# A change to a kernel

A Trainium2 kernel in raw Bass. Each change is traced through the code before it is run; then its result is given, and at the end why.

## The inputs

From the reference program:

~~~python
D_MODEL = 1024
BATCH = 1
SEQ = 128
DEPTH = 2
DEC_BATCH = 1
DEC_SEQ = 512
PAST_LEN = 128
GRID_W = 64
HEAD_DIM = 64
N_BRANCH = 4
BRANCH_DIM = D_MODEL // N_BRANCH
NA_HEADS = BRANCH_DIM // HEAD_DIM
NA_WIN_H = 8
NA_WIN_W = 16
NA_QCOLS = 16
NA_KCOLS = 32
SWA_Q_HEADS = BRANCH_DIM // HEAD_DIM
SWA_KV_HEADS = 2
SWA_WINDOW = 128
SWA_BLOCK = 128
FNET_GROUPS = 4
FNET_GROUP_DIM = BRANCH_DIM // FNET_GROUPS
DIFF_HEADS = 4
DIFF_V_DIM = BRANCH_DIM // DIFF_HEADS
DIFF_QK_DIM = DIFF_V_DIM // 2
D_FF = ((-(-8 * D_MODEL // 3)) + 255) // 256 * 256
Q_BLOCK = 128
ROPE_BASE = 10000.0
NORM_EPS = 1e-6
NEG_INF = -1e30
NA_W = NA_HEADS * HEAD_DIM
SWA_QW = SWA_Q_HEADS * HEAD_DIM
SWA_KW = SWA_KV_HEADS * HEAD_DIM
FNET_W = FNET_GROUPS * FNET_GROUP_DIM
DIFF_QKW = DIFF_HEADS * 2 * DIFF_QK_DIM
DIFF_VW = DIFF_HEADS * DIFF_V_DIM
SPLIT_SIZES = (NA_W, NA_W, NA_W, SWA_QW, SWA_KW, SWA_KW, FNET_W, DIFF_QKW, DIFF_QKW, DIFF_VW)
kernel_name = "hybrid_flow_prefix_step"
~~~

The reference program's inputs, by name, type and shape:

~~~text
x_prompt: float32 [1, 128, 1024]
x_sample: float32 [1, 512, 1024]
cache_na_kv: float32 [1, 2, 2, 128, 4, 64]
cache_swa_kv: float32 [1, 2, 2, 128, 2, 64]
cache_diff_kv: float32 [1, 2, 2, 128, 4, 64]
c: float32 [1, 1024]
c_ctx: float32 [1024]
norm1_g: float32 [2, 1024]
norm2_g: float32 [2, 1024]
ada_w: float32 [2, 1024, 6144]
ada_b: float32 [2, 6144]
w_in: float32 [2, 1024, 2304]
na_rpb: float32 [2, 4, 15, 31]
swa_sink: float32 [2, 4]
diff_lambda: float32 [2, 4, 32]
diff_subln_g: float32 [2, 64]
w_branch: float32 [2, 4, 256, 1024]
w_gate: float32 [2, 1024, 4096]
b_gate: float32 [2, 4096]
w_o: float32 [2, 1024, 1024]
w_ffn_in: float32 [2, 1024, 5632]
w_ffn_out: float32 [2, 2816, 1024]
final_norm_g: float32 [1024]
~~~

## The kernel

This version passes the check below. Parts that the changes do not touch are left out, as marked.

~~~python
from contextlib import ExitStack
import math
import numpy as np
import concourse.bass as bass
from concourse import mybir
F32 = mybir.dt.float32
F32R = mybir.dt.float32r
ALU = mybir.AluOpType
ACT = mybir.ActivationFunctionType
AX = mybir.AxisListType
P = 128
DM = 1024
KD = DM // P
NCTX, NLAT = 128, 512
T = NCTX + NLAT
TH = T // 2
TILES = T // P
L = 2
DFF = 2816
HD = 64
GRID_W = 64
PAST = 128
KEYS = NLAT + PAST
EPS = 1e-6
SC_HEAD = HD ** -0.5
LOWEST = -3.0e38
SC_DIFF = 32 ** -0.5
NA_Q, SWA_Q, DIFF_Q, NA_K, DIFF_K, SWA_K = 0, 2, 4, 6, 8, 10
IN_A, IN_B = 10, 8
QK = IN_A + 1
V_NA, V_SWA, V_DIFF = 0, 256, 384
NBR = 4
FA, FB = 12, 10
N_GATE = KD * NBR
SLOTS = (IN_A + IN_B, N_GATE, KD, 2 * FA, KD, 2 * FB, KD)
SLOT0 = [sum(SLOTS[:i]) for i in range(8)]
CHUNKS = (IN_A + IN_B, 2 * N_GATE, KD, 2 * FA, KD, 2 * FB, KD)
D0 = [sum(CHUNKS[:i]) // 2 for i in range(8)]
UNITS = (KD, KD + 2, KD, KD, FA, KD, FB)
PER_SLOT = SLOT0[7] // 2
PER_DR = D0[7]
W_IN, GATE, W_O, FF_A, OUT_A, FF_B, OUT_B = range(7)
ADA_A, ADA_B = 0, 48
AG_E, AG_L = 2, 4
ROUNDS = 2 * (AG_E + AG_L)
MODS_LATE, MODS_EARLY = 768, 832
def groups_in(l):
    return (0, 1, 2) if l == 0 else (1, 2)
NV_TM = IN_B - 1
NS = NLAT // 2 + 1
PAIRS = [("na", t, c) for t in (None, 0, 1, 2, 3) for c in range(2)] + \
        [("swa", t, c) for t in (None, 0, 1, 2, 3) for c in range(2)] + \
        [("df", t, h) for t in (None, 0, 1, 2, 3) for h in range(4)]
NP = len(PAIRS)
F_OF = [sum(1 if k == "df" else 2 for k, _, _ in PAIRS[:p]) for p in range(NP + 1)]
NF = F_OF[NP]
BRANCH_ORDER = (2, 0, 1, 3)
STEPS = KD + 2
TURN_NA, TURN_SWA, TURN_DF = 11, 21, NP
def step_order():
    first = NBR * KD - KD
    jobs = [[(n, k) for k in range(STEPS)] for n in range(N_GATE)]
    order = [step for n in range(first) for step in jobs[n]]
    order += jobs[first][:KD] + jobs[first + 1][:KD] + jobs[first][KD:] + jobs[first + 1][KD:]
    return order + [step for n in range(first + 2, N_GATE) for step in jobs[n]]
def fill_plan():
    order, at, fill = step_order(), 0, {}
    def take(p, place, n):
        nonlocal at
        fill[p, place] = order[at:at + n]
        at += n
# ... lines 72 to 87 left out
FILL = fill_plan()
def gates_in(p, place):
    return [n for n, k in FILL.get((p, place), ()) if k == KD - 1]
def ups_in(p, place):
    return [n for n, k in FILL.get((p, place), ()) if k == STEPS - 1]
def ups_of(p):
    return [n for place in "axbz" for n in ups_in(p, place)]
def starts_in(p):
    return [n for place in "faxbz" for n, k in FILL.get((p, place), ()) if k == 0]
def job(n):
    b, kd = BRANCH_ORDER[n // KD], n % KD
    return b, kd, NBR * kd + b
def span_of(kind, t):
    if t is None:
        return 0, 0
    if kind != "swa":
        return 0, 4
    lo, hi = max(0, t - 1), min(3, t + 1)
    return lo, hi - lo + 1
V_N1, V_N2, V_ADAB, V_BG, V_SINK, V_SUBG, V_LAM, V_LI, NV = 0, 8, 16, 64, 96, 100, 101, 229, 231
C_ID, C_ONE, C_RS, C_RD, C_CB, C_SB, C_C1, C_S1, NCC = [i * P for i in range(9)]
def build(nc, xT, ada, adb, win, wgu, wo, wff, wfa, wfb, vec, cond, fgv, cst, rope, dft, bias, ckT, cvt,
          yT, okT, ovt):
    with ExitStack() as ctx:
        def sem(name):
            return ctx.enter_context(nc.semaphore(name))
        def at(off, name, shape, dt=F32):
            return nc.alloc_sbuf_tensor_at(name, shape, dt, offset=off)
        where = 16512
        def room(size):
            nonlocal where
            where += -(-size // 32) * 32
            return where - -(-size // 32) * 32
        TB = 4 * T
# ... lines 122 to 127 left out
        H = at(b_, "H", [P, 2, KD, T], F32R)
        adae = at(b_, "adae", [P, 2 * AG_E, 4, KD * P])
        V = at(c_, "V", [P, TILES, 640])
        G = at(c_, "G", [P, 2, FA, T], F32R)
        BR = at(e_, "BR", [P, 2, 4, T], F32R)
# ... lines 133 to 139 left out
        prob, sp = at(prob_, "prob", [P, 2, KEYS + 1]), at(sp_, "sp", [P, 2, KEYS + 1])
        cv, bt = at(cv_, "cv", [P, 640]), at(bt_, "bt", [P, 2, KEYS])
        sm = at(prob_, "sm", [P, 4, KD * P])
        smc, smc3, smh = at(c_, "smc", [P, 3, KD * P]), at(pts_, "smc3", [P, 1, KD * P]), at(b_, "smh", [P, 4, KD * P])
        o_ = room(TILES * 256 * 4)
        otm, FU = at(o_, "otm", [P, TILES, 256]), at(o_, "FU", [P, TILES, 256])
        grow = at(room(KD * P * 4), "grow", [P, KD * P])
        tmp = at(room(4 * TB), "tmp", [P, 4, T])
        wst = at(room(2 * FA * P * 4), "wst", [P, 2, FA * P])
        wr = at(room(4 * FA * P * 4), "wr", [P, 2, 2, FA * P], F32R)
        con = at(room(NCC * 4), "con", [P, NCC])
        cds = at(room(KD * 32 * 4), "cds", [P, KD, 32])
        vc = at(room(NV * 4), "vc", [P, NV])
        cd = at(room(KD * 2 * 4), "cd", [P, KD, 2])
        fg = at(room(KD * 4), "fg", [P, KD])
        mod = at(room(48 * 2 * 4), "mod", [P, 48, 2])
        am = at(room(2 * KD * 2 * 4), "am", [P, 2, KD, 2])
        st = at(room(96 * 4), "st", [P, 96])
        assert where <= 229344, where
        nm, rs, rv = st[:, 0:4], st[:, 4:8], st[:, 64:72]
        lam2, neglam, c1 = st[:, 12:14], st[:, 14:15], st[:, 16:18]
        epst = st[:, 18:19]
        rt = st[:, 72:72 + TILES]
        ssq, srt = st[:, 20:40], st[:, 40:60]
        sel = st[:, 80:82]
        xs = nc.dram_tensor("xs", (P, KD, T), F32, kind="Internal").ap()
        lp = [ctx.enter_context(nc.psum_tensor(f"lp{i}", [P, 2, 512], F32)) for i in range(2)]
        ss = [ctx.enter_context(nc.psum_tensor(f"ss{i}", [P, 2, 512], F32)) for i in range(2)]
        sflat = [t[:, :, :].rearrange("p a b -> p (a b)") for t in ss]
        def halves(ap):
            return ap.rearrange("p (h t) -> p h t", h=2)
        ld_x, ld_c, ld_v, ld_cd, ld_r, ld_f = [sem(n) for n in ("ld_x", "ld_c", "ld_v", "ld_cd", "ld_r", "ld_f")]
# ... lines 172 to 175 left out
        grow_out, group_turned = sem("grow_out"), sem("group_turned")
# ... lines 177 to 201 left out
        mods, mod_out = sem("mods"), sem("mod_out")
# ... lines 203 to 210 left out
        SPLITS = (KD, KD, KD, FA, FB)
        SP0 = [sum(SPLITS[:i]) for i in range(6)]
        PER_SPL = SP0[5]
        PER_VF = 1 + KD // 2 + KD
        S_H1, S_MG, S_H2, S_GA, S_GB = range(5)
        HI0, PER_HI = {S_MG: 0, S_GA: KD, S_GB: KD + FA}, KD + FA + FB
        PER_BR = 2 * NBR
        N_DF = sum(1 for k, _, _ in PAIRS if k == "df")
        def odd_h(l, k):
            return l * PER_VF + (k + 1) // 2
        def gate0(l):
            return 1 + l * PER_DR + D0[GATE]
        NHALF = KEYS // 2
        FOUR_AT = 12
        def four_rows(p):
            kind, t, _ = PAIRS[p]
            return kind == "df" and t is not None
        def first_score(p):
            kind, t, c = PAIRS[p]
            return NLAT - NHALF if four_rows(p) else NLAT - span_of(kind, t)[1] * P
        def combs(l, p):
            return l * N_DF + p - (NP - N_DF) + 1
        def behind(l, stage, j, s):
            last = SLOTS[stage] // 2 - 1
            if not isinstance(j, int) or j < last:
                return l, stage, j + 1, s
            return (l, stage + 1, 0, s) if stage < OUT_B else (l + 1, W_IN, 0, s) if l + 1 < L else None
        ident, ones = con[:, C_ID:C_ID + P], con[:, C_ONE:C_ONE + P]
        class Own:
            def __init__(self, eng, s):
                self.eng, self.s, self.n = eng, s, 0
            def mark(self, ins):
                self.n += 1
                ins.then_inc(self.s, 1)
            def wait(self):
                self.eng.wait_ge(self.s, self.n)
            def step(self, ins):
                self.mark(ins)
                self.wait()
        M_BR = 2
        def merged(i, k):
            return BR[:, i, k, :] if k < M_BR else H[:, i, k, :]
        def turn_at(l, c):
            if l and c == 2:
                return 0
            i = c // 4 - 1
            return groups_in(l)[i] if c % 4 == 0 and 0 <= i < len(groups_in(l)) else None
        def rounds_late(l):
            return 2 * AG_E + l * ROUNDS
        def rounds_next(l):
            return rounds_late(l) + 2 * AG_L
        TURNS = [(c, C_RS) for c in (SWA_Q, SWA_Q + 1, SWA_K)] + [(c, C_RD) for c in (DIFF_Q, DIFF_Q + 1, DIFF_K, DIFF_K + 1)]
        block = ctx.enter_context(nc.Block())
        @block.sync
        def _(sy):
# ... lines 266 to 271 left out
            def weight(l, stage, src, j, s, skip=0):
                n = l * PER_SLOT + SLOT0[stage] // 2 + j
                sy.wait_ge(w_lo[s], 1 + n)
                sy.dma_start(wst[:, s, 0:UNITS[stage] * P], src[l, 2 * j + s + skip]).then_inc(ld_w[s], 16)
            def job_weight(l, n):
                s = n % 2
                sy.wait_ge(w_lo[s], 1 + l * PER_SLOT + SLOT0[GATE] // 2 + n // 2)
                sy.dma_start(wst[:, s, 0:UNITS[GATE] * P], wgu[l, job(n)[2]]).then_inc(ld_w[s], 16)
            def quad(l, first, r, n):
                sy.wait_ge(ada_round, n)
                sy.dma_start(sm[:], adb[l, bass.ds(first + 4 * r, 4)].rearrange("c p k -> p c k")).then_inc(ld_m, 16)
# ... lines 283 to 300 left out
            for l in range(L):
# ... lines 302 to 374 left out
                for stage, src in ((OUT_A, wfa), (FF_B, wff), (OUT_B, wfb)):
# ... lines 376 to 388 left out
                    if stage == OUT_A and l + 1 < L:
                        sy.wait_ge(mod_out, AG_L * (l + 1))
                        sy.dma_start(vc[:], vec[l + 1]).then_inc(ld_v, 16)
                if l + 1 < L:
                    for s in range(2):
# ... lines 394 to 406 left out
        def _(pe):
            def product(out, w, act, k, first, last):
                for i, (wi, ai) in enumerate(((0, 0), (0, 1), (1, 0))):
                    for h in range(2):
                        mm = pe.matmul(out[:, h, 0:TH], w[wi], act[:, ai, k, h * TH:(h + 1) * TH],
                                       start=first and i == 0, stop=last and i == 2)
                return mm
            def weight_unit(s, n):
                return [wr[:, s, i, n * P:(n + 1) * P] for i in range(2)]
            def chunk(l, stage, j, s, act, kk, ready=None, halfway=None):
                pe.wait_ge(drained[s], 1 + l * PER_DR + D0[stage] + j)
                for n, k in enumerate(kk):
                    if halfway is not None and n == len(kk) // 2:
                        halfway()
                    if ready is not None:
                        pe.wait_ge(split, l * PER_SPL + SP0[ready] + n + 1)
                    mm = product(lp[s], weight_unit(s, n), BR if stage == W_O and k < M_BR else act, k, n == 0, n == len(kk) - 1)
                mm.then_inc(lin[s], 1)
            def first_pair(l, stage, ready):
                for s in range(2):
                    weights(l, stage, 0, s)
                    pe.wait_ge(drained[s], 1 + l * PER_DR + D0[stage])
                both = 5
                for k, s in [(k, s) for k in range(both) for s in range(2)] + [(k, s) for s in range(2) for k in range(both, KD)]:
                    if s == 0:
                        pe.wait_ge(split, l * PER_SPL + SP0[ready] + k + 1)
                    mm = product(lp[s], weight_unit(s, k), H, k, k == 0, k == KD - 1)
                    if k == KD - 1:
                        mm.then_inc(lin[s], 1)
            def weights(l, stage, j, s):
                pe.wait_ge(w_lo[s], 1 + l * PER_SLOT + SLOT0[stage] // 2 + j + 1)
            def fill(l, p, place):
                for n, k in FILL.get((p, place), ()):
                    s = n % 2
                    if k < KD:
# ... lines 442 to 445 left out
                        if k == KD - 1:
                            mm.then_inc(lin[0], 1)
                    else:
                        if k == KD:
                            pe.wait_ge(drained[1], gate0(l) + n)
                            pe.wait_ge(br_lo, l * PER_BR + 2 * (n // KD) + 2)
                        mm = product(lp[1], weight_unit(s, k), BR, 2 * (n // KD % 2) + k - KD, k == KD, k == STEPS - 1)
                        if k == STEPS - 1:
                            mm.then_inc(lin[1], 1)
            def modulate(rows, units, q):
                for h in range(2):
                    for j in range(4):
                        mm = pe.matmul(rows[32 * j:32 * j + 32, h, :], cds[:, 4 * q + j, :],
                                       units[j][:, h * 512:(h + 1) * 512], start=(q == 0), stop=(q == 1))
                mm.then_inc(ada_round, 1)
            def turn_group(n, col):
                pe.wait_ge(grow_out, n)
                for c in range(KD):
                    mm = pe.matmul(sflat[1][:, col + 2 * c:col + 2 * c + 2], grow[:, c * P:(c + 1) * P], sel,
                                   start=True, stop=True)
                mm.then_inc(group_turned, 1)
            def norm_sum(n):
                pe.wait_ge(ld_c, 16)
                pe.wait_ge(sqs, n)
                for t in range(TILES):
                    mm = pe.matmul(ss[0][:, 0, t:t + 1], sqacc[:, t * P:(t + 1) * P], ones[:, 0:1], start=True, stop=True)
                mm.then_inc(nsum, 1)
            def norm_spread(n):
                for t in range(TILES):
                    pe.wait_ge(diag, n * TILES + t + 1)
                    mm = pe.matmul(sflat[0][:, t * P:(t + 1) * P], ones, rstd[:, t * P:(t + 1) * P], start=True, stop=True)
                mm.then_inc(nbc, 1)
            def unit(p, u):
                kind, t, c = PAIRS[p]
                if kind == "na":
                    return NA_Q + c, NA_K + c, 64 * u, 64, c
                if kind == "swa":
                    return SWA_Q + c, SWA_K, 64 * u, 64, 2
                return DIFF_Q + c // 2, DIFF_K + c // 2, (c % 2) * 64 + 32 * u, 32, 3 + c // 2
            def scores(l, p):
# ... lines 486 to 498 left out
                if four_rows(p):
# ... lines 500 to 505 left out
                    for u in range(2):
                        _, _, r, m, _ = unit(p, u)
                        r = (r + HD) % P
                        pe.matmul(sflat[u][:, NLAT:NLAT + NHALF], qk[r:r + m, NA_Q + c // 2, q0:q0 + P],
                                  qk[r:r + m, NA_K + c // 2, 0:NHALF], start=True, stop=True).then_inc(s_ready, 1)
                    return
                if n:
# ... lines 513 to 523 left out
            def turn_probs(l, p):
                kind, t, c = PAIRS[p]
                _, n = span_of(kind, t)
                for u in range(F_OF[p + 1] - F_OF[p]):
                    if kind == "df":
                        pe.wait_ge(s_comb, combs(l, p))
                    else:
                        pe.wait_ge(s_exp, 2 * (l * NP + p) + u + 1)
                    for j in range(4 - n, 5):
                        mm = pe.transpose(sflat[u][:, j * P:(j + 1) * P], prob[:, u, j * P:(j + 1) * P], ident)
                    mm.then_inc(t_done, 1)
            def values(l, p):
                kind, t, c = PAIRS[p]
                lo, n = span_of(kind, t)
                for u in range(F_OF[p + 1] - F_OF[p]):
# ... lines 539 to 545 left out
                    for j in range(4 - n, 5):
                        val = V[:, 0, v0:v0 + HD] if t is None else \
                            cv[:, v0:v0 + HD] if j == 4 else V[:, 1 + lo + j - (4 - n), v0:v0 + HD]
                        mm = pe.matmul(sflat[f % 2][:, KEYS:KEYS + HD], pts[:, f % 2, j * P:(j + 1) * P], val,
                                       start=(j == 4 - n), stop=(j == 4))
                    mm.then_inc(pv_done, 1)
            def turn_branch(l, p):
                for c in range(2):
                    for t in range(TILES):
                        mm = pe.transpose(sflat[c][:, t * P:(t + 1) * P], otm[:, t, c * P:(c + 1) * P], ident)
                    mm.then_inc(bt_done, 1)
            quads = [0, 0]
            def four(t):
                return [t[:, j, :] for j in range(4)]
            def quad_in(i, parts=1):
                quads[i] += parts
                pe.wait_ge((ld_m, ld_m2)[i], 16 * quads[i])
            pe.wait_ge(cond_wide, 1)
            for l in range(L):
                if l == 0:
                    for g in range(AG_E):
                        for q in range(2):
                            pe.wait_ge(ld_a[2 * g + q], 16)
                            modulate(lp[g], four(adae[:, 2 * g + q]), q)
                        if g == 0:
                            norm_sum(KD)
                            norm_spread(0)
                            turn_group(1, MODS_EARLY)
                    turn_group(2, MODS_EARLY + 2 * KD)
                else:
                    pe.wait_ge(mods, 2 * l + 1)
                    quad_in(0)
                    modulate(ss[1], four(sm), 0)
                    norm_sum(l * 2 * KD + KD)
                    quad_in(1)
# ... lines 581 to 583 left out
                for c in range(IN_A + IN_B):
                    s = c % 2
                    g = turn_at(l, c)
                    def turn_late():
                        if AG_L * l + g:
                            pe.wait_ge(mod_out, AG_L * l + g)
                        if c > IN_A + 1:
                            pe.wait_ge(v_out, l * NV_TM + c - 1 - IN_A)
                        turn_group(late + g + 1, MODS_LATE + 2 * KD * g)
                    if c == 0:
                        first_pair(l, W_IN, S_H1)
                    elif c > 1:
                        weights(l, W_IN, c // 2, s)
                        chunk(l, W_IN, c // 2, s, H, range(KD), halfway=turn_late if g is not None else None)
                    if c > IN_A:
                        j, b = c - 1 - IN_A, (c - 1) % 2
                        pe.wait_ge(drained[b], 1 + l * PER_DR + (c - 1) // 2 + 1)
                        if l * NV_TM + j:
                            pe.wait_ge(v_out, l * NV_TM + j)
                        pe.wait_ge(mod_out, AG_L * l + AG_L - (1 if c >= 4 * len(groups_in(l)) else 2))
                        for t in range(TILES):
                            mm = pe.transpose(sflat[1][:, t * P:(t + 1) * P], tmp[:, 2 + b, t * P:(t + 1) * P], ident)
                        mm.then_inc(turned, 1)
                    if c % 2 and c < 4 * len(groups_in(l)):
                        quad_in(0)
                        modulate(ss[0], four(sm), c // 2 % 2)
                pe.wait_ge(mod_out, AG_L * (l + 1) - 1)
                pe.wait_ge(ld_d, 16 * (l + 1))
                for c in range(2):
# ... lines 613 to 617 left out
                    for i in range(2):
                        mm = pe.matmul(ss[c][:, i, NLAT - P:NLAT], FU[:, 0, c * P:(c + 1) * P],
                                       con[:, C_C1 + i * P:C_C1 + (i + 1) * P], start=True, stop=True)
                    mm.then_inc(f1, 1)
                for s in range(2):
                    pe.wait_ge(drained[s], gate0(l))
# ... lines 624 to 629 left out
                for c in range(2):
                    for i in range(2):
                        mm = pe.matmul(ss[0][:, c, NLAT - P:NLAT], con[:, C_CB + i * P:C_CB + (i + 1) * P], ftp[:, c, i, :],
                                       start=(i == 0), stop=(i == 1))
                mm.then_inc(f3, 1)
                for p in range(NP + 1):
                    if p:
                        turn_probs(l, p - 1)
                    fill(l, p, "a")
                    if 1 <= p <= len(TURNS):
                        pe.wait_ge(pt_out, l * NF + F_OF[p - 1] + 1)
                        n = p - 1
                        pe.matmul(ss[0][:, 0, :], con[:, TURNS[n][1]:TURNS[n][1] + P], qk[:, TURNS[n][0], NCTX:T],
                                  start=True, stop=True).then_inc(rot, 1)
                    if p in (TURN_NA, TURN_SWA):
                        pe.wait_ge(pt_out, l * NF + F_OF[p])
# ... lines 646 to 671 left out
                for ff, out, inner in ((FF_A, OUT_A, S_GA), (FF_B, OUT_B, S_GB)):
                    if ff == FF_A and l + 1 < L:
                        for r in range(2 * AG_E):
                            if r == 0:
                                first_pair(l, ff, S_H2)
                            with pe.Fori(max(3 * r, 1), 3 * r + 3) as j:
                                for s in range(2):
                                    weights(l, ff, j, s)
                                    chunk(l, ff, j, s, H, range(KD))
                            if r == 0:
                                turn_group(late + AG_L, MODS_LATE + 2 * KD * (AG_L - 1))
                            if r % 2 == 0 and r:
                                turn_group(rounds_next(l) // 2 + r // 2, MODS_EARLY + 2 * KD * (r // 2 - 1))
                            quad_in(0)
                            modulate(ss[0], four(sm), r % 2)
                    else:
                        if ff == FF_A:
                            first_pair(l, ff, S_H2)
                            with pe.Fori(1, 3) as j:
                                for s in range(2):
                                    weights(l, ff, j, s)
                                    chunk(l, ff, j, s, H, range(KD))
                            turn_group(late + AG_L, MODS_LATE + 2 * KD * (AG_L - 1))
                        with pe.Fori(3 if ff == FF_A else 0, SLOTS[ff] // 2) as j:
                            for s in range(2):
                                weights(l, ff, j, s)
                                chunk(l, ff, j, s, H, range(KD))
                    if ff == FF_B and l + 1 < L:
                        pe.wait_ge(mod_out, AG_L * (l + 1))
                        turn_group(rounds_next(l) // 2 + AG_E, MODS_EARLY + 2 * KD * (AG_E - 1))
                    with pe.Fori(0, KD // 2) as j:
                        for s in range(2):
                            weights(l, out, j, s)
                            chunk(l, out, j, s, G, range(UNITS[out]), ready=None if s else inner)
            norm_sum(L * 2 * KD + KD)
            norm_spread(2 * L)
        @block.scalar
        def _(act):
            own = Own(act, a_own)
            def root(n):
                act.wait_ge(nsum, n)
                act.activation(rt, ss[0][:, 0, 0:TILES], ACT.Sqrt, bias=epst, scale=1.0 / DM).then_inc(nrt, 1)
            def weight_hi(at):
# ... lines 715 to 724 left out
                else:
                    act.wait_ge(lin[s], 1 + l * PER_DR + D0[stage] + j)
                act.activation(wr[:, s, 0, 0:w], wst[:, s, 0:w], ACT.Copy).then_inc(w_hi[s], 1)
            def jobs_hi(l, jobs):
                for n in jobs:
                    weight_hi(behind(l, GATE, n // 2, n % 2))
            def h_hi_part(l, k):
                if k % 2 == 0:
                    act.wait_ge(norm_x, l * 2 * KD + k + 1)
                    act.activation(xn[:, k, 0:NCTX], xn[:, k, 0:NCTX], ACT.Identity, bias=mod[:, k, 0:1],
                                   scale=am[:, 0, k, 0:1])
                    own.step(act.activation(xn[:, k, NCTX:T], xn[:, k, NCTX:T], ACT.Identity,
                                            bias=mod[:, k, 1:2], scale=am[:, 0, k, 1:2]))
                else:
                    act.wait_ge(v_f, odd_h(l, k))
                act.activation(H[:, 0, k, :], xn[:, k, :], ACT.Copy).then_inc(h_hi, 1)
            def gate_tanh(l, jobs):
                for n in jobs:
                    act.wait_ge(lin[0], gate0(l) + n + 1)
                    act.wait_ge(drained[1], gate0(l) + n - 1)
                    i = V_BG + job(n)[2]
                    act.activation(halves(tmp[:, 2 + n % 2, :]), lp[0][:, :, 0:TH], ACT.Tanh,
                                   bias=vc[:, i:i + 1], scale=0.5).then_inc(drained[0], 1)
            def exps(l, p):
                kind, t, c = PAIRS[p]
# ... lines 750 to 766 left out
            def probs_out(l, p):
                kind, t, c = PAIRS[p]
                lo = NLAT - span_of(kind, t)[1] * P
                for u in range(F_OF[p + 1] - F_OF[p]):
                    f = F_OF[p] + u
                    act.wait_ge(t_done, l * NF + f + 1)
                    if l * NF + f >= 2:
                        act.wait_ge(pv_done, l * NF + f - 1)
                    act.activation(pts[:, f % 2, lo:KEYS], sflat[u][:, lo:KEYS], ACT.Copy).then_inc(pt_out, 1)
            def branch_hi(l, i, gain=1.0):
                for c in range(2):
                    act.wait_ge(bt_done, l * 6 + 2 * (i - 1) + c + 1)
                    act.activation(BR[:, 0, 2 * (i % 2) + c, :], sflat[c][:, 0:T], ACT.Copy, scale=gain).then_inc(br_hi, 1)
            act.wait_ge(ld_cd, 16)
            own.step(act.activation(tmp[:, 2, 0:2 * KD], cd[:, :, :].rearrange("p k c -> p (k c)"), ACT.Silu))
# ... lines 782 to 785 left out
            def root_table():
                act.activation(st[:, 84:85], epst, ACT.Sqrt)
# ... lines 788 to 790 left out
                    act.wait_ge(sqs, k - 1)
                act.activation(tmp[:, 2 + k % 2, :], x[:, k, :], ACT.Square).then_inc(sq, 1)
            def grow_copy(rows, n):
                act.wait_ge(ada_round, 2 * n)
                if n >= 2:
                    act.wait_ge(group_turned, n - 1)
                act.activation(grow[:], rows[:, :, :].rearrange("p a b -> p (a b)"), ACT.Copy).then_inc(grow_out, 1)
            for l in range(L):
                act.wait_ge(ld_v, 16 * (l + 1))
                if l == 0:
                    grow_copy(lp[0], 1)
                act.wait_ge(sqs, l * 2 * KD + KD)
                root(l * 2 + 1)
                act.wait_ge(nbc, l * 2 + 1)
                act.activation(rstd[:], sflat[0][:, 0:T], ACT.Copy).then_inc(nrs, 1)
                if l == 0:
                    for s in range(2):
# ... lines 808 to 837 left out
                act.activation(ft[:, 0, :, 0:NS], ss[0][:, :, 0:NS], ACT.Copy)
                act.activation(ftp[:, 0, :, :], ss[0][:, :, NLAT - P:NLAT], ACT.Copy).then_inc(f2, 1)
                act.wait_ge(f3, l + 1)
                for c in range(2):
                    act.activation(fs[:, c, :], ss[1][:, c, 0:NS], ACT.Copy, scale=(NLAT * HD) ** -0.5).then_inc(f_sin, 1)
                for c in range(2):
                    act.wait_ge(f4, 2 * l + c + 1)
                    act.activation(BR[:, 0, c, :], tmp[:, c, :], ACT.Copy).then_inc(br_hi, 1)
                for p in range(NP + 1):
                    if p:
# ... lines 848 to 864 left out
                def merged_hi(kk):
                    for k in kk:
                        act.wait_ge(v_f, l * PER_VF + 1 + KD // 2 + k + 1)
                        act.activation(merged(0, k), mg[:, k, :], ACT.Copy, scale=0.5).then_inc(a_hi, 1)
# ... lines 869 to 878 left out
                def squares(stage, j, sq0):
                    for s in range(2):
                        act.wait_ge(drained[s], 1 + l * PER_DR + D0[stage] + j + 1)
                        act.wait_ge(sqs, sq0 + 2 * j + s - 1)
                        act.activation(tmp[:, 2 + s, :], x[:, 2 * j + s, :], ACT.Square).then_inc(sq, 1)
                        weight_hi(behind(l, stage, j, s))
# ... lines 885 to 898 left out
                    def hidden(i, s):
                        act.wait_ge(lin[0], 1 + l * PER_DR + D0[ff] + i + 1)
                        act.activation(halves(tmp[:, 2 + s, :]), lp[0][:, :, 0:TH], ACT.Silu).then_inc(drained[0], 1)
                        weight_hi(behind(l, ff, i, 0))
                        weight_hi(behind(l, ff, i, 1))
                        act.wait_ge(drained[1], 1 + l * PER_DR + D0[ff] + i + 1)
                        act.activation(G[:, 0, i, :] if isinstance(i, int) else G[:, 0, bass.ds(i, 1), :]
                                       .rearrange("p a t -> p (a t)"), tmp[:, s, :], ACT.Copy).then_inc(a_hi, 1)
# ... lines 907 to 918 left out
                        def next_weights(j):
                            for s in range(2):
                                weight_hi(behind(l, OUT_A, j, s))
# ... lines 922 to 931 left out
        def _(ve):
            own = Own(ve, v_own)
            def rstd_of(n):
                ve.wait_ge(nrt, n)
                own.step(ve.reciprocal(rt, rt))
                for t in range(TILES):
                    ve.tensor_scalar(rstd[:, t * P:(t + 1) * P], ident, rt[:, t:t + 1], None, ALU.mult).then_inc(diag, 1)
                ve.wait_ge(nbc, n)
            def sum_square(n, k2):
                ve.wait_ge(sq, n)
                ve.tensor_tensor(sqacc[:], sqacc[:], tmp[:, 2 + k2, :], ALU.add).then_inc(sqs, 1)
                ve.wait_ge(sqs, n)
            def normalised(k, over_rms):
                ve.tensor_tensor(xn[:, k, :], x[:, k, :], over_rms, ALU.mult).then_inc(norm_x, 1)
            def odd(l, k):
                ve.wait_ge(norm_x, l * 2 * KD + k + 1)
                for a, b, c in ((0, NCTX, 0), (NCTX, T, 1)):
                    m = ve.tensor_scalar(xn[:, k, a:b], xn[:, k, a:b], am[:, 0, k, c:c + 1],
                                         mod[:, k, c:c + 1], ALU.mult, ALU.add)
                m.then_inc(v_f, 1)
            def weight_lo(at):
                if at is None:
                    return
                l, stage, j, s = at
                n = l * PER_SLOT + SLOT0[stage] // 2 + j
                w = UNITS[stage] * P
                ve.wait_ge(w_hi[s], n + 1)
                ve.tensor_tensor(wr[:, s, 1, 0:w], wst[:, s, 0:w], wr[:, s, 0, 0:w].bitcast(F32), ALU.subtract).then_inc(w_lo[s], 1)
            def jobs_lo(l, jobs):
                for n in jobs:
                    weight_lo(behind(l, GATE, n // 2, n % 2))
            def h_lo_part(l, k):
                ve.wait_ge(h_hi, l * 2 * KD + k + 1)
                ve.tensor_tensor(H[:, 1, k, :], xn[:, k, :], H[:, 0, k, :].bitcast(F32), ALU.subtract).then_inc(split, 1)
            def gains(which, scale, gain, n):
                for c in range(2):
                    m = ve.scalar_tensor_tensor(out=am[:, which, :, c], in0=mod[:, scale:scale + KD, c], scalar=1.0,
                                                in1=vc[:, gain:gain + KD], op0=ALU.add, op1=ALU.mult)
                m.then_inc(mods, 1)
                ve.wait_ge(mods, n)
            def residual(l, stage, j, s, gate):
                ve.wait_ge(lin[s], 1 + l * PER_DR + D0[stage] + j + 1)
                k = 2 * j + s
                for a, b, c in ((0, NCTX, 0), (NCTX, TH, 1), (TH, T, 1)):
                    h = a // TH
                    m = ve.scalar_tensor_tensor(out=x[:, k, a:b], in0=lp[s][:, h, a - h * TH:b - h * TH],
                                                scalar=mod[:, gate + 2 * j + s, c:c + 1], in1=x[:, k, a:b],
                                                op0=ALU.mult, op1=ALU.add)
                m.then_inc(drained[s], 1)
            def modulation(first, n, turned_groups, col, read=None):
                ve.wait_ge(group_turned, turned_groups)
                for c in range(2):
                    m = ve.tensor_tensor(mod[:, first:first + n, c], sflat[1][:, col + c:col + 2 * n:2],
                                         vc[:, V_ADAB + first:V_ADAB + first + n], ALU.add)
                if read is None:
                    own.step(m)
                else:
                    m.then_inc(read, 1)
            def merge(l, jobs):
                for n in jobs:
# ... lines 992 to 996 left out
                    if not first:
                        own.wait()
                    if last and kd:
                        ve.wait_ge(v_f, l * PER_VF + 1 + KD // 2 + kd)
                    ve.scalar_tensor_tensor(out=halves(mg[:, kd, :] if first else tmp[:, 1, :]), in0=gate, scalar=1.0, in1=up,
                                            op0=ALU.add, op1=ALU.mult).then_inc(drained[1], 1)
                    if not first:
                        ve.wait_ge(drained[1], gate0(l) + n + 1)
# ... lines 1005 to 1009 left out
            def maxima(l, p):
# ... lines 1011 to 1013 left out
                for u in range(2):
# ... lines 1015 to 1023 left out
                    if kind == "swa" and not n:
                        own.step(ve.tensor_copy(sp[:, u, lo:KEYS], S[:, lo:KEYS]))
                        ve.tensor_reduce(mx, sp[:, u, lo:KEYS + 1], AX.X, ALU.max, negate=True).then_inc(s_pre, 1)
                    elif kind == "swa" or (kind == "na" and n):
                        if kind == "na":
# ... lines 1029 to 1041 left out
            def rotate(l, n):
                ve.wait_ge(rot, l * len(TURNS) + n + 1)
                ve.tensor_tensor(tmp[:, 0, 0:NLAT], ss[0][:, 0, :], rp[n >= 3][:, 1, :], ALU.mult).then_inc(rot_read, 1)
            def rotated(l, n):
                c = TURNS[n][0]
                ve.wait_ge(rot_read, l * len(TURNS) + n + 1)
                own.step(ve.tensor_tensor(tmp[:, 1, 0:NLAT], qk[:, c, NCTX:T], rp[n >= 3][:, 0, :], ALU.mult))
                ve.tensor_tensor(qk[:, c, NCTX:T], tmp[:, 0, 0:NLAT], tmp[:, 1, 0:NLAT], ALU.add).then_inc(roped, 1)
                ve.wait_ge(roped, l * len(TURNS) + n + 1)
            def sums(l, p):
                kind, t, c = PAIRS[p]
                lo = NLAT - span_of(kind, t)[1] * P
                g = 2 * (l * NP + p)
                q, q8 = g % 4, g % 8
                ve.wait_ge(s_exp, g + 2)
                own.step(ve.reciprocal(rv[:, q8:q8 + 2], rs[:, q:q + 2]))
                if kind == "df":
                    own.step(ve.scalar_tensor_tensor(out=c1[:, 0:1], in0=rs[:, q:q + 1], scalar=neglam,
                                                     in1=rv[:, q8 + 1:q8 + 2], op0=ALU.mult, op1=ALU.mult))
                    ve.scalar_tensor_tensor(out=prob[:, 0, lo:KEYS], in0=prob[:, 1, lo:KEYS], scalar=c1[:, 0:1],
                                            in1=prob[:, 0, lo:KEYS], op0=ALU.mult, op1=ALU.add).then_inc(s_comb, 1)
            def outputs(l, p):
                kind, t, c = PAIRS[p]
                g = 2 * (l * NP + p)
                for u in range(F_OF[p + 1] - F_OF[p]):
# ... lines 1067 to 1071 left out
                    ve.wait_ge(pv_done, l * NF + f + 1)
                    ve.tensor_scalar(to, sflat[f % 2][:, KEYS:KEYS + HD], rv[:, q8:q8 + 1], None, ALU.mult).then_inc(o_out, 1)
                    if kind == "df":
                        i = tile * 4 + h
# ... lines 1076 to 1082 left out
            def branch_lo(l, i, gain=None):
                for c in range(2):
                    ve.wait_ge(br_hi, l * PER_BR + 2 * i + c + 1)
                    hi, lo = BR[:, 0, 2 * (i % 2) + c, :].bitcast(F32), BR[:, 1, 2 * (i % 2) + c, :]
                    if gain is None:
                        m = ve.tensor_tensor(lo, sflat[c][:, 0:T], hi, ALU.subtract)
                    else:
                        m = ve.scalar_tensor_tensor(out=lo, in0=sflat[c][:, 0:T], scalar=gain, in1=hi,
                                                    op0=ALU.mult, op1=ALU.subtract)
                    m.then_inc(br_lo, 1)
            def early(l):
                ve.wait_ge(ld_v, 16 * (l + 1))
                modulation(0, KD * AG_E, AG_E + l * (AG_E + AG_L), MODS_EARLY)
                gains(0, 8, V_N1, 2 * l + 1)
            ve.memset(epst, EPS)
            ve.memset(cds[:], 0.0).then_inc(cond_ready, 1)
            own.step(ve.memset(sqacc[:], 0.0))
            ve.wait_ge(ld_c, 16)
            own.step(ve.tensor_reduce(sel, ident.rearrange("p (j r) -> p r j", j=4)[:, 0:2, :], AX.X, ALU.add))
            for k in range(KD):
                sum_square(k + 1, k % 2)
            for l in range(L):
                ve.wait_ge(ld_v, 16 * (l + 1))
                ah = l * PER_HI
                late = AG_E + l * (AG_E + AG_L)
# ... lines 1108 to 1119 left out
                        odd(l, k)
                    if k >= 2:
                        h_lo_part(l, k - 2)
                for c in range(IN_A + IN_B):
                    g = turn_at(l, c)
                    if g is not None:
                        modulation(KD * (AG_E + g), KD, late + g + 1, MODS_LATE + 2 * KD * g, mod_out)
                        if g == 2:
                            ve.wait_ge(mod_out, AG_L * l + g + 1)
                            gains(1, 32, V_N2, 2 * l + 2)
                    if c > IN_A:
                        j = c - 1 - IN_A
                        ve.wait_ge(turned, l * NV_TM + j + 1)
                        to = V[:, :, j * P:(j + 1) * P] if j < 5 else FU[:, :, (j - 5) * P:(j - 4) * P]
                        ve.tensor_copy(to, sflat[1][:, 0:T].rearrange("p (t c) -> p t c", t=TILES)).then_inc(v_out, 1)
                    weight_lo(behind(l, W_IN, c // 2, c % 2))
                for i in range(2):
# ... lines 1137 to 1184 left out
                def merged_lo(kk):
                    for k in kk:
                        ve.wait_ge(a_hi, ah + HI0[S_MG] + k + 1)
                        ve.scalar_tensor_tensor(out=merged(1, k), in0=mg[:, k, :], scalar=0.5, in1=merged(0, k).bitcast(F32),
                                                op0=ALU.mult, op1=ALU.subtract).then_inc(split, 1)
# ... lines 1190 to 1200 left out
                def outer(stage, j, gate, sq0):
                    for s in range(2):
                        residual(l, stage, j, s, gate)
                        if sq0 is not None:
                            sum_square(sq0 + 2 * j + s + 1, s)
                        weight_lo(behind(l, stage, j, s))
# ... lines 1207 to 1210 left out
                for k in range(KD + 2):
# ... lines 1212 to 1218 left out
                    if k == KD + 1:
                        own.wait()
                    if k >= 2:
                        ve.wait_ge(h_hi, (l * 2 + 1) * KD + k - 1)
# ... lines 1223 to 1227 left out
                for ff, out, n, f0, sg in ((FF_A, OUT_A, FA, 0, S_GA), (FF_B, OUT_B, FB, FA, S_GB)):
                    def hidden(i, s):
                        weight_lo(behind(l, ff, i, 0))
                        ve.wait_ge(lin[1], 1 + l * PER_DR + D0[ff] + i + 1)
                        ve.wait_ge(drained[0], 1 + l * PER_DR + D0[ff] + i + 1)
                        ve.tensor_tensor(halves(tmp[:, s, :]), lp[1][:, :, 0:TH], halves(tmp[:, 2 + s, :]), ALU.mult)\
                            .then_inc(drained[1], 1)
                        weight_lo(behind(l, ff, i, 1))
                        ve.wait_ge(drained[1], 1 + l * PER_DR + D0[ff] + i + 1)
                        ve.wait_ge(a_hi, ah + HI0[sg] + i + 1)
                        g = [G[:, h, i, :] if isinstance(i, int) else G[:, h, bass.ds(i, 1), :].rearrange("p a t -> p (a t)")
                             for h in range(2)]
                        ve.tensor_tensor(g[1], tmp[:, s, :], g[0].bitcast(F32), ALU.subtract).then_inc(split, 1)
                    with ve.Fori(0, n // 2 - 1) as j:
                        for s in range(2):
                            hidden(2 * j + s, s)
                    for s in range(2):
                        hidden(n - 2 + s, s)
                    if ff == FF_A:
                        g = AG_L - 1
                        modulation(KD * (AG_E + g), KD, late + AG_L + (l + 1 < L), MODS_LATE + 2 * KD * g, mod_out)
                        ve.wait_ge(mod_out, AG_L * (l + 1))
                    sq0 = l * 2 * KD + 2 * KD if out == OUT_B else None
                    if out == OUT_B and l + 1 < L:
                        early(l + 1)
                    with ve.Fori(0, KD // 2 - 1) as j:
                        outer(out, j, 40, sq0)
# ... lines 1255 to 1266 left out
    rows, cols = np.arange(NLAT) // GRID_W, np.arange(NLAT) % GRID_W
# ... lines 1268 to 1288 left out
def biases(rpb):
    tok = np.arange(NLAT)
    r, c = tok // GRID_W, tok % GRID_W
    cs = np.clip(c - 8, 0, GRID_W - 16)
    dr = r[None, :] - r[:, None] + 7
    dc = c[None, :] - c[:, None] + 15
    valid = (c[None, :] >= cs[:, None]) & (c[None, :] < cs[:, None] + 16)
    out = np.zeros((L, 5, NLAT, KEYS), np.float32)
    out[:, :4, :, :NLAT] = np.where(valid, rpb[:, :, dr, np.clip(dc, 0, 30)], np.float32(-1e30))
    out[:, 4, :, :NLAT] = np.where(np.abs(tok[None, :] - tok[:, None]) <= 128, 0, -1e30).astype(np.float32)
    return np.ascontiguousarray(out.reshape(L, 5, 4, P, KEYS).transpose(0, 2, 1, 3, 4))
def tiles(w):
    *lead, k, m = w.shape
    w = w.reshape(*lead, k // P, P, m // P, P)
    n = len(lead)
    w = w.transpose(*range(n), n + 2, n + 1, n, n + 3)
    return np.ascontiguousarray(w.reshape(*lead, m // P, P, k))
def kernel(**inputs):
    import concourse.bacc as _bacc
    from concourse.bass_utils import run_bass_kernel_spmd as _run
    I = {k: np.asarray(v) for k, v in inputs.items()}
    f4 = np.float32
    def col(v):
        return np.swapaxes(v.reshape(*v.shape[:-1], -1, P), -1, -2)
    x = np.concatenate([I["x_prompt"][0], I["x_sample"][0]], 0)
    A = {"xT": np.ascontiguousarray(x.T.reshape(KD, P, T).transpose(1, 0, 2))}
# ... lines 1315 to 1335 left out
    A["vec"] = np.ascontiguousarray(np.concatenate(
        [col(I["norm1_g"]), col(I["norm2_g"]), col(I["ada_b"]), bg, rep(I["swa_sink"]), col(np.tile(I["diff_subln_g"], 2)),
# ... lines 1338 to 1349 left out
    args = [nc.dram_tensor(n, a.shape, mybir.dt.from_np(a.dtype), kind="ExternalInput").ap() for n, a in A.items()]
    for n, shape in (("yT", (P, KD, T)), ("okT", (L, P, 5, NCTX)), ("ovt", (L, NCTX, 640))):
        args.append(nc.dram_tensor(n, shape, F32, kind="ExternalOutput").ap())
# ... lines 1353 to 1362 left out
~~~

## The check

Each version is built for the chip and then run in the instruction-level simulator with its race detector on. The run must end, and the outputs must be finite and agree with the reference within bounds. A version can fail by a data race, a semaphore race, a deadlock, NaN or inf, wrong values, a read of memory that it has not written, or a refusal by the build. The simulator fills memory that was never written with NaN and refuses most reads of bytes that still belong to an earlier tile.

## Change 1, to the kernel above

~~~diff
--- before.py
+++ after.py
@@ -43,7 +43,7 @@
 ADA_A, ADA_B = 0, 48
 AG_E, AG_L = 2, 4
 ROUNDS = 2 * (AG_E + AG_L)
-MODS_LATE, MODS_EARLY = 768, 832
+MODS_LATE, MODS_EARLY = 768, 512
 def groups_in(l):
     return (0, 1, 2) if l == 0 else (1, 2)
 NV_TM = IN_B - 1
@@ -143,7 +143,8 @@
         smc, smc3, smh = at(c_, "smc", [P, 3, KD * P]), at(pts_, "smc3", [P, 1, KD * P]), at(b_, "smh", [P, 4, KD * P])
         o_ = room(TILES * 256 * 4)
         otm, FU = at(o_, "otm", [P, TILES, 256]), at(o_, "FU", [P, TILES, 256])
-        grow = at(room(KD * P * 4), "grow", [P, KD * P])
+        GQ = KD * P // 4
+        grow = at(room(GQ * 4), "grow", [P, GQ])
         tmp = at(room(4 * TB), "tmp", [P, 4, T])
         wst = at(room(2 * FA * P * 4), "wst", [P, 2, FA * P])
         wr = at(room(4 * FA * P * 4), "wr", [P, 2, 2, FA * P], F32R)
@@ -161,7 +162,6 @@
         epst = st[:, 18:19]
         rt = st[:, 72:72 + TILES]
         ssq, srt = st[:, 20:40], st[:, 40:60]
-        sel = st[:, 80:82]
         xs = nc.dram_tensor("xs", (P, KD, T), F32, kind="Internal").ap()
         lp = [ctx.enter_context(nc.psum_tensor(f"lp{i}", [P, 2, 512], F32)) for i in range(2)]
         ss = [ctx.enter_context(nc.psum_tensor(f"ss{i}", [P, 2, 512], F32)) for i in range(2)]
@@ -453,16 +453,16 @@
                         if k == STEPS - 1:
                             mm.then_inc(lin[1], 1)
             def modulate(rows, units, q):
-                for h in range(2):
+                for k in range(4):
                     for j in range(4):
-                        mm = pe.matmul(rows[32 * j:32 * j + 32, h, :], cds[:, 4 * q + j, :],
-                                       units[j][:, h * 512:(h + 1) * 512], start=(q == 0), stop=(q == 1))
+                        mm = pe.matmul(rows[32 * j:32 * j + 32, 0, 0:GQ], cds[:, 4 * q + k, :], units[k][:, j * GQ:(j + 1) * GQ],
+                                       start=(q == 0 and k == 0), stop=(q == 1 and k == 3))
                 mm.then_inc(ada_round, 1)
             def turn_group(n, col):
                 pe.wait_ge(grow_out, n)
                 for c in range(KD):
-                    mm = pe.matmul(sflat[1][:, col + 2 * c:col + 2 * c + 2], grow[:, c * P:(c + 1) * P], sel,
-                                   start=True, stop=True)
+                    j = slice(32 * (c // 2), 32 * (c // 2) + 32)
+                    mm = pe.transpose(sflat[1][:, col + 32 * c:col + 32 * c + 32], grow[j, c % 2 * P:c % 2 * P + P], ident[j, j])
                 mm.then_inc(group_turned, 1)
             def norm_sum(n):
                 pe.wait_ge(ld_c, 16)
@@ -571,7 +571,7 @@
                             norm_sum(KD)
                             norm_spread(0)
                             turn_group(1, MODS_EARLY)
-                    turn_group(2, MODS_EARLY + 2 * KD)
+                    turn_group(2, MODS_EARLY + 32 * KD)
                 else:
                     pe.wait_ge(mods, 2 * l + 1)
                     quad_in(0)
@@ -589,7 +589,7 @@
                             pe.wait_ge(mod_out, AG_L * l + g)
                         if c > IN_A + 1:
                             pe.wait_ge(v_out, l * NV_TM + c - 1 - IN_A)
-                        turn_group(late + g + 1, MODS_LATE + 2 * KD * g)
+                        turn_group(late + g + 1, MODS_LATE)
                     if c == 0:
                         first_pair(l, W_IN, S_H1)
                     elif c > 1:
@@ -679,9 +679,9 @@
                                     weights(l, ff, j, s)
                                     chunk(l, ff, j, s, H, range(KD))
                             if r == 0:
-                                turn_group(late + AG_L, MODS_LATE + 2 * KD * (AG_L - 1))
+                                turn_group(late + AG_L, MODS_LATE)
                             if r % 2 == 0 and r:
-                                turn_group(rounds_next(l) // 2 + r // 2, MODS_EARLY + 2 * KD * (r // 2 - 1))
+                                turn_group(rounds_next(l) // 2 + r // 2, MODS_EARLY + 32 * KD * (r // 2 - 1))
                             quad_in(0)
                             modulate(ss[0], four(sm), r % 2)
                     else:
@@ -691,14 +691,14 @@
                                 for s in range(2):
                                     weights(l, ff, j, s)
                                     chunk(l, ff, j, s, H, range(KD))
-                            turn_group(late + AG_L, MODS_LATE + 2 * KD * (AG_L - 1))
+                            turn_group(late + AG_L, MODS_LATE)
                         with pe.Fori(3 if ff == FF_A else 0, SLOTS[ff] // 2) as j:
                             for s in range(2):
                                 weights(l, ff, j, s)
                                 chunk(l, ff, j, s, H, range(KD))
                     if ff == FF_B and l + 1 < L:
                         pe.wait_ge(mod_out, AG_L * (l + 1))
-                        turn_group(rounds_next(l) // 2 + AG_E, MODS_EARLY + 2 * KD * (AG_E - 1))
+                        turn_group(rounds_next(l) // 2 + AG_E, MODS_EARLY + 32 * KD * (AG_E - 1))
                     with pe.Fori(0, KD // 2) as j:
                         for s in range(2):
                             weights(l, out, j, s)
@@ -794,7 +794,7 @@
                 act.wait_ge(ada_round, 2 * n)
                 if n >= 2:
                     act.wait_ge(group_turned, n - 1)
-                act.activation(grow[:], rows[:, :, :].rearrange("p a b -> p (a b)"), ACT.Copy).then_inc(grow_out, 1)
+                act.activation(grow[:], rows[:, 0, 0:GQ], ACT.Copy).then_inc(grow_out, 1)
             for l in range(L):
                 act.wait_ge(ld_v, 16 * (l + 1))
                 if l == 0:
@@ -981,7 +981,7 @@
             def modulation(first, n, turned_groups, col, read=None):
                 ve.wait_ge(group_turned, turned_groups)
                 for c in range(2):
-                    m = ve.tensor_tensor(mod[:, first:first + n, c], sflat[1][:, col + c:col + 2 * n:2],
+                    m = ve.tensor_tensor(mod[:, first:first + n, c], sflat[1][:, col + c:col + 32 * n - 31 + c:32],
                                          vc[:, V_ADAB + first:V_ADAB + first + n], ALU.add)
                 if read is None:
                     own.step(m)
@@ -1098,7 +1098,6 @@
             ve.memset(cds[:], 0.0).then_inc(cond_ready, 1)
             own.step(ve.memset(sqacc[:], 0.0))
             ve.wait_ge(ld_c, 16)
-            own.step(ve.tensor_reduce(sel, ident.rearrange("p (j r) -> p r j", j=4)[:, 0:2, :], AX.X, ALU.add))
             for k in range(KD):
                 sum_square(k + 1, k % 2)
             for l in range(L):
@@ -1123,7 +1122,7 @@
                 for c in range(IN_A + IN_B):
                     g = turn_at(l, c)
                     if g is not None:
-                        modulation(KD * (AG_E + g), KD, late + g + 1, MODS_LATE + 2 * KD * g, mod_out)
+                        modulation(KD * (AG_E + g), KD, late + g + 1, MODS_LATE, mod_out)
                         if g == 2:
                             ve.wait_ge(mod_out, AG_L * l + g + 1)
                             gains(1, 32, V_N2, 2 * l + 2)
@@ -1245,7 +1244,7 @@
                         hidden(n - 2 + s, s)
                     if ff == FF_A:
                         g = AG_L - 1
-                        modulation(KD * (AG_E + g), KD, late + AG_L + (l + 1 < L), MODS_LATE + 2 * KD * g, mod_out)
+                        modulation(KD * (AG_E + g), KD, late + AG_L + (l + 1 < L), MODS_LATE, mod_out)
                         ve.wait_ge(mod_out, AG_L * (l + 1))
                     sq0 = l * 2 * KD + 2 * KD if out == OUT_B else None
                     if out == OUT_B and l + 1 < L:
~~~

### Trace

1. The hunks, in order.
- `MODS_EARLY` 832 → 512, a column of `sflat[1]`, the first of bank 1 of `ss[1]`.
- `grow` shrinks from [P,1024] to [P,GQ], GQ = 256.
- `sel`, a slice of `st`, is dropped.
- `modulate` loops over contraction chunk k and quadrant j, writing `rows[32j:32j+32, 0, 0:GQ]`.
- `turn_group` makes 8 transposes from 32-partition blocks of `grow` and `ident` into 32 columns each.
- `turn_group(2, ...)` in layer 0 moves to `MODS_EARLY + 32*KD`.
- Late turns all use column 768. Early turns step by 256 columns.
- `grow_copy` reads `rows[:, 0, 0:GQ]`.
- `modulation` reads with step 32.
- The `tensor_reduce` that made `sel` is removed.
- The two late `modulation` calls use column 768.

2. Arithmetic of `modulate`. The old code paired `cds[:, 4q+j]` with `units[j]` and left four partial sums in four quadrants, which `sel` summed. The new code pairs `cds[:, 4q+k]` with `units[k][:, 256j:256j+256]`. At q=0, k=0, j=0..3 each start one quadrant. k=1..3 accumulate, then q=1, k=0..3 accumulate, and k=3 stops. Quadrant j then holds the complete sum for outputs 256j to 256j+255. Does one `start` clear another group? The Trainium skill's PSUM page clears per bank × written quadrant, and M=32 writes exactly one quadrant, so no. That page also lets different column tiles share a bank.

3. Are all 32 rows of each block defined? `cds` is memset to zero in full and its stationary slice has 32 columns, so rows 2 to 31 are written as products of the stored columns. `grow` has all 128 partitions and 256 columns written by one activation before `grow_out`. No unwritten bytes reach the transposes.

4. Arithmetic of `turn_group`. For c=0: block 0:32, columns 0:128. For c=3: block 32:64, columns 128:256, which are outputs 256+128 = 384 = 3·128. For c=7: block 96:128, columns 128:256, outputs 896 onward. Input [32,128], identity `ident[j, j]` [32,32] on the diagonal, output [128,32]. Shapes fit, and a fp32 transpose into a fp32 PSUM tensor is an allowed dtype. Row start 96 is one of the listed 0/32/64/96 tile positions. The output for condition c lands in column `col + 32*chunk + c`.

5. `modulation` slices. For n=16, col=512, c=1: 513 : 994 : 32 gives 16 elements, last 993. For n=8, col=768, c=0: 768 : 993 : 32 gives 8 elements, last 992. Both lie within 1024 and match the n columns of `mod`. Only one tensor input is in PSUM. Closed.

6. Who writes the identity before PE reads it? `norm_sum(KD)` contains `pe.wait_ge(ld_c, 16)` and stands before `turn_group(1, MODS_EARLY)` at g=0. Closed by that line. The removed `own.step` lowers `Own.n` along with the semaphore, since `mark` counts both, so later waits on `v_own` agree. DVE still does `ve.wait_ge(ld_c, 16)`.

7. Overlap of early group 2 and the late groups, both at 768..1023. Layer 0, g=0: `if AG_L * l + g` is 0, so there is no `mod_out` wait. Can the late turn at c=4 overwrite the early columns before DVE reads them? `first_pair` waits on `split`, which DVE raises in `h_lo_part`. H needs `am` and `mod`, made by `early` after its `modulation`, and DVE waits on `own.step` there. The read precedes. Later groups: g=1 waits `mod_out` ≥ 1 and g=2 waits ≥ 2. For l=1, g=0 waits ≥ 4, then 5, then 6. Group 3 follows `pe.wait_ge(mod_out, AG_L * (l + 1) - 1)`. Sharing the columns is ordered.

8. Overlap of early group 1 (512..767) with V transposes (0..639) and attention (to 703). Next-layer group 1 is written at r=2 in FF_A, after attention and after the r=0 late turn. DVE's late read waits `late + AG_L + (l + 1 < L)`, so the r=2 turn finishes before DVE reads bank 1. The group 2 turn in FF_B waits `mod_out ≥ AG_L*(l+1)`. `early(l+1)` then precedes the next W_IN, whose H depends on it. V transposes at c=11 onward therefore come after the read. At c=12, l=0, `v_out ≥ 1` guards DVE's copy from bank 1 before the late turn, and `mod_out ≥ 3` guards the following transpose. Closed.

9. `modulate(ss[1], ...)` at l=1 uses bank 0 only, after `pe.wait_ge(mods, 2*l+1)`, which follows the early read. `grow` reuse is still guarded by `group_turned >= n - 1`. Part of the second l=1 round is left out.

10. The new tile positions. The old turn had K=128 for all c, one row tile, so eight writes into bank 1 occupied the same rows. The new eight use row tiles 0,0,32,32,64,64,96,96, all writing partitions 0..127 of bank 1 of `ss[1]`. With col=512 the pair c=1 / c=2 writes columns 544..575 and 576..607. Is anything between them? The loop holds one `pe.wait_ge(grow_out, n)` before all of them and one increment after the last; no wait separates c=1 from c=2, c=3 from c=4 or c=5 from c=6.

11. Does queue order cover that? The Trainium skill's TensorE page says matmuls start and end in program order, but also that those in different row groups run concurrently, starting about 4 ns apart. Its PSUM page says different row tiles cannot access one bank at the same time, that software must synchronise them, and that two such writes in one bank × quadrant raised the collision error from 4 fp32 columns up. Here each write has 32 columns. Disjoint columns do not help, since the collision goes by bank × quadrant. In-order completion is no protection against overlap.

12. Does the passing code contain such a pair? The printed score line for the 32-row case sends u=0 and u=1 to `sflat[0]` and `sflat[1]`, distinct banks; the rest of `scores` is partly left out. In `modulate` the four tiles are column tiles. The finding therefore belongs to the new `turn_group`, met first at `turn_group(1, MODS_EARLY)`, in layer 0.

13. Weighing. Values, shapes, slices, columns and semaphores all close. What remains is the unsynchronised sharing of bank 1 of `ss[1]` by four row tiles, present in every `turn_group` call. It depends on overlap inside PE, and whether the check flags two writes of one engine is not settled by the printed lines, so the doubt is large. If flagged, it is a PSUM bank conflict, before any numeric fault. The forecast is B, narrowly over a pass.

Verdict before the run: it fails with a data race (chance of passing: 47 in 100).

### Result

The version failed with a data race.

~~~text
PsumBankConflict: PSUM bank conflict (core 0): PE WRITE(ss1) and the earlier PE WRITE(ss1) both use PSUM bank 7, partitions 0-31, and nothing orders them: the earlier instruction is PE instruction #44 and engine PE is only synchronized with PE instructions through #37. PSUM collision: two Tensor Engine matmuls from different row tiles (stationary operands at SBUF partitions 0 and 32, tiling mode 32x128) write the same PSUM bank quadrant (partitions 0-127 and 0-127) without ordering. The PE array runs different row tiles of one tiling mode concurrently; on trn2 this is NRT error 1004 (PSUM_COLLISION) at 4 or more fp32 columns per matmul and silently wrong sums at 1-2 columns.
Prior Instruction I-920 :  PE Matmult out=[dt.float32@ss1_set+544:[[1024, 128], [1, 32]]] in=[dt.float32@con_81_set:[[1024, 32], [1, 32]], dt.float32@grow_77_set+128:[[256, 32], [1, 128]]] start_tensor_calc=True stop_tensor_calc=True is_transpose=True tile_size=(32, 128) tile_position=(0, 0) 
Current Instruction I-921 :  PE Matmult out=[dt.float32@ss1_set+576:[[1024, 128], [1, 32]]] in=[dt.float32@con_81_set+32800:[[1024, 32], [1, 32]], dt.float32@grow_77_set+8192:[[256, 32], [1, 128]]] start_tensor_calc=True stop_tensor_calc=True is_transpose=True tile_size=(32, 128) tile_position=(32, 0) 
~~~

## Trying a fix

Steps 10 and 11 found it: I-920 is c=1 (columns 544 on, tile position 0) and I-921 is c=2 (columns 576 on, tile position 32), both in bank 7 through `ss1`. A completion count must separate the row tiles inside `turn_group`.

~~~diff
--- before.py
+++ after.py
@@ -175,4 +175,5 @@
         ld_m, ld_m2, ada_round = sem("ld_m"), sem("ld_m2"), sem("ada_round")
         grow_out, group_turned = sem("grow_out"), sem("group_turned")
+        tile_turned = sem("tile_turned")
         ld_w = [sem(f"ld_w{i}") for i in range(2)]
         ld_b = [sem(f"ld_b{i}") for i in range(2)]
@@ -462,6 +463,10 @@
                 pe.wait_ge(grow_out, n)
                 for c in range(KD):
+                    if c and c % 2 == 0:
+                        pe.wait_ge(tile_turned, 3 * (n - 1) + c // 2)
                     j = slice(32 * (c // 2), 32 * (c // 2) + 32)
                     mm = pe.transpose(sflat[1][:, col + 32 * c:col + 32 * c + 32], grow[j, c % 2 * P:c % 2 * P + P], ident[j, j])
+                    if c % 2 and c < KD - 1:
+                        mm.then_inc(tile_turned, 1)
                 mm.then_inc(group_turned, 1)
             def norm_sum(n):
~~~

Each row tile now starts after the previous tile's second transpose has completed. The count rests on n running 1 to 12 in order, which the printed calls give: 1, 2, 3 to 6, 7, 8, 9 to 12. Successive groups are ordered through `group_turned` and `grow_out`. A second fault hidden behind this one, such as in the moved columns, is the main remaining risk; the extra semaphore is a small one. Chance of passing: 85 in 100.

The patched version passed the check.

The run confirms that three completion waits per group on `tile_turned` are enough for this check; the patched version was not run on a chip. The patch cures the fault and orders only the boundaries between row tiles. It gives up the overlap of different row tiles and takes one more semaphore. The run of 1 to 12 partly rests on left-out lines: `late` is printed for DVE, not for PE.

## Why change 1 failed

Different row tiles of one tiling mode may not write one PSUM bank × quadrant at once without ordering, even on disjoint columns; program order does not prevent the overlap. The rule is in the message and on the Trainium skill's PSUM page. Before the change the stationary slice `grow[:, c * P:(c + 1) * P]` had all 128 rows, so every write came from one row tile. A run on the chip would be exposed too: that page measured the collision error at this width.

The trace in hindsight. The forecast was right. Steps 10 and 11 decided it, with the row-tile rule and an exact pair that the message confirms.

Step 8 has one false figure: "attention (to 703)". The row-split scores write `sflat[u][:, NLAT:NLAT + NHALF]`, and `NHALF` is 640/2 = 320, so `sflat[1]` is written to column 831. Its ordering conclusion concerned later turns and is not touched by that.

Step 7 rested on left-out lines for layer 0, where the call of `early` is not printed; step 9 says that part of its round is left out.

The result settles the doubt left in step 13: two unordered TensorE writes from different row tiles of one tiling mode into one bank × quadrant are flagged. The patched version passed with those writes ordered and the moved columns unchanged.

To carry over. When a TensorE product or transpose is cut into blocks of fewer than 128 contraction rows, list each block's row start, tiling mode and output bank: two different row starts of one tiling mode into one bank × quadrant need ordering between them, even on disjoint columns.
